# Split point of the third query/key projection unit around the first head's score matmuls on TensorE

A Trainium2 kernel in raw Bass, reviewed for correctness before it was run.

## The reference

~~~python
import math
import jax, jax.numpy as jnp
from jax import lax
import numpy as np
D_MODEL = 1024
BATCH = 1
SEQ = 512
DEPTH = 1
N_HEADS = 8
HEAD_DIM = 64
V_DIM = 2 * HEAD_DIM
QK_WIDTH = N_HEADS * 2 * HEAD_DIM
ATTN_WIDTH = N_HEADS * V_DIM
Q_BLOCK = 128
SSM_WIDTH = D_MODEL // 2
SSM_GROUP = 16
SSM_GROUPS = SSM_WIDTH // SSM_GROUP
SSM_STATE = 64
DT_MIN = 1e-3
DT_MAX = 1e-1
D_FF = 4 * D_MODEL
N_BUCKETS = 32
MAX_DISTANCE = 128
EPS = 1e-6
IN_WIDTH = 2 * QK_WIDTH + ATTN_WIDTH + SSM_WIDTH + 2 * D_MODEL
SPLITS = [QK_WIDTH, 2 * QK_WIDTH, 2 * QK_WIDTH + ATTN_WIDTH,
          2 * QK_WIDTH + ATTN_WIDTH + SSM_WIDTH,
          2 * QK_WIDTH + ATTN_WIDTH + SSM_WIDTH + D_MODEL]
kernel_name = 'hybrid_diffattn_s5_gated_block'
def rmsnorm(x, g):
    xf = x.astype(jnp.float32)
    y = xf * lax.rsqrt(jnp.mean(xf * xf, axis=-1, keepdims=True) + EPS)
    return (y * g.astype(jnp.float32)).astype(x.dtype)
def lambda_init_fn(layer):
    return 0.8 - 0.6 * math.exp(-0.3 * layer)
def t5_bucket(rel):
    n = jnp.maximum(rel, 0)
    max_exact = N_BUCKETS // 2
    is_small = n < max_exact
    large = max_exact + (jnp.log(jnp.maximum(n, 1).astype(jnp.float32) / max_exact)
                         / math.log(MAX_DISTANCE / max_exact)
                         * (N_BUCKETS - max_exact)).astype(jnp.int32)
    large = jnp.minimum(large, N_BUCKETS - 1)
    return jnp.where(is_small, n, large)
def diff_attention(q, k, v, rel_bias, lam, subln_g, lam_init):
    b, l = q.shape[0], q.shape[1]
    nb = l // Q_BLOCK
    q = q.reshape(b, l, N_HEADS, 2, HEAD_DIM).transpose(0, 2, 3, 1, 4)
    k = k.reshape(b, l, N_HEADS, 2, HEAD_DIM).transpose(0, 2, 3, 1, 4)
    v = v.reshape(b, l, N_HEADS, V_DIM).transpose(0, 2, 1, 3)
    q_blocks = q.reshape(b, N_HEADS, 2, nb, Q_BLOCK, HEAD_DIM).transpose(3, 0, 1, 2, 4, 5)
    k_pos = jnp.arange(l)
    scale = HEAD_DIM ** -0.5
    def one_block(args):
        q_blk, i = args
        q_pos = i * Q_BLOCK + jnp.arange(Q_BLOCK)
        rel = q_pos[:, None] - k_pos[None, :]
        bias = rel_bias[t5_bucket(rel)].astype(jnp.float32).transpose(2, 0, 1)
        s = jnp.einsum('bhmqd,bhmkd->bhmqk', q_blk, k).astype(jnp.float32) * scale
        s = s + bias[None, :, None]
        s = jnp.where((rel >= 0)[None, None, None], s, -jnp.inf)
        p = jax.nn.softmax(s, axis=-1)
        w = p[:, :, 0] - lam * p[:, :, 1]
        return jnp.einsum('bhqk,bhkv->bhqv', w.astype(v.dtype), v)
    o = lax.map(one_block, (q_blocks, jnp.arange(nb)))
    o = o.transpose(1, 0, 3, 2, 4).reshape(b, l, N_HEADS, V_DIM)
    o = rmsnorm(o, subln_g) * (1.0 - lam_init)
    return o.reshape(b, l, ATTN_WIDTH)
def _complex_affine_combine(e1, e2):
    a1r, a1i, b1r, b1i = e1
    a2r, a2i, b2r, b2i = e2
    ar = a2r * a1r - a2i * a1i
    ai = a2r * a1i + a2i * a1r
    br = a2r * b1r - a2i * b1i + b2r
    bi = a2r * b1i + a2i * b1r + b2i
    return (ar, ai, br, bi)
def s5_ssm(u, a_re, a_im, log_dt, b_re, b_im, c_re, c_im, d_skip):
    bsz, l = u.shape[0], u.shape[1]
    uf = u.astype(jnp.float32).reshape(bsz, l, SSM_GROUPS, SSM_GROUP)
    dt = jnp.exp(log_dt.astype(jnp.float32))[:, None]
    ar = a_re.astype(jnp.float32)
    ai = a_im.astype(jnp.float32)
    mag = jnp.exp(ar * dt)
    lb_re = mag * jnp.cos(ai * dt)
    lb_im = mag * jnp.sin(ai * dt)
    nr = lb_re - 1.0
    ni = lb_im
    den = ar * ar + ai * ai
    cr = ((nr * ar + ni * ai) / den)[..., None]
    ci = ((ni * ar - nr * ai) / den)[..., None]
    br = b_re.astype(jnp.float32)
    bi = b_im.astype(jnp.float32)
    bb_re = cr * br - ci * bi
    bb_im = cr * bi + ci * br
    bu_re = jnp.einsum('blgh,gph->blgp', uf, bb_re)
    bu_im = jnp.einsum('blgh,gph->blgp', uf, bb_im)
    lam_re = jnp.broadcast_to(lb_re, bu_re.shape)
    lam_im = jnp.broadcast_to(lb_im, bu_im.shape)
    _, _, s_re, s_im = lax.associative_scan(
        _complex_affine_combine, (lam_re, lam_im, bu_re, bu_im), axis=1)
    y = (jnp.einsum('blgp,ghp->blgh', s_re, c_re.astype(jnp.float32))
         - jnp.einsum('blgp,ghp->blgh', s_im, c_im.astype(jnp.float32))
         + d_skip.astype(jnp.float32).reshape(SSM_GROUPS, SSM_GROUP) * uf)
    return y.reshape(bsz, l, SSM_WIDTH).astype(u.dtype)
def setup_inputs(seed: int = 0) -> dict:
    key = jax.random.key(seed)
    ks = jax.random.split(key, 24)
    f32 = jnp.float32
    nrm = lambda k, shape, s: jax.random.normal(k, shape, f32) * s
    n_idx = jnp.arange(SSM_STATE, dtype=f32)
    a_re = -0.5 + nrm(ks[9], (DEPTH, SSM_GROUPS, SSM_STATE), 0.01)
    a_im = math.pi * n_idx[None, None, :] + nrm(ks[10], (DEPTH, SSM_GROUPS, SSM_STATE), 0.01)
    log_dt = jax.random.uniform(ks[11], (DEPTH, SSM_GROUPS), f32,
                                math.log(DT_MIN), math.log(DT_MAX))
    b_scale = (0.5 / SSM_GROUP) ** 0.5
    c_scale = (0.5 / SSM_STATE) ** 0.5
    return {
        'x': jax.random.normal(ks[0], (BATCH, SEQ, D_MODEL), f32),
        'g_mix': 1.0 + nrm(ks[1], (DEPTH, D_MODEL), 0.02),
        'w_in': nrm(ks[2], (DEPTH, D_MODEL, IN_WIDTH), D_MODEL ** -0.5),
        'lambda_q1': nrm(ks[3], (DEPTH, HEAD_DIM), 0.1),
        'lambda_k1': nrm(ks[4], (DEPTH, HEAD_DIM), 0.1),
        'lambda_q2': nrm(ks[5], (DEPTH, HEAD_DIM), 0.1),
        'lambda_k2': nrm(ks[6], (DEPTH, HEAD_DIM), 0.1),
        'subln_g': 1.0 + nrm(ks[7], (DEPTH, V_DIM), 0.02),
        'rel_bias': nrm(ks[8], (N_BUCKETS, N_HEADS), 0.5),
        'ssm_a_re': a_re,
        'ssm_a_im': a_im,
        'ssm_log_dt': log_dt,
        'ssm_b_re': nrm(ks[12], (DEPTH, SSM_GROUPS, SSM_STATE, SSM_GROUP), b_scale),
        'ssm_b_im': nrm(ks[13], (DEPTH, SSM_GROUPS, SSM_STATE, SSM_GROUP), b_scale),
        'ssm_c_re': nrm(ks[14], (DEPTH, SSM_GROUPS, SSM_GROUP, SSM_STATE), c_scale),
        'ssm_c_im': nrm(ks[15], (DEPTH, SSM_GROUPS, SSM_GROUP, SSM_STATE), c_scale),
        'ssm_d': nrm(ks[16], (DEPTH, SSM_WIDTH), 1.0),
        'w_glu': nrm(ks[17], (DEPTH, SSM_WIDTH, 2 * D_MODEL), SSM_WIDTH ** -0.5),
        'w_out': nrm(ks[18], (DEPTH, D_MODEL, D_MODEL), D_MODEL ** -0.5),
        'g_mlp': 1.0 + nrm(ks[19], (DEPTH, D_MODEL), 0.02),
        'w1': nrm(ks[20], (DEPTH, D_MODEL, D_FF), D_MODEL ** -0.5),
        'w2': nrm(ks[21], (DEPTH, D_FF, D_MODEL), D_FF ** -0.5),
        'g_final': 1.0 + nrm(ks[22], (D_MODEL,), 0.02),
    }
def reference(x, g_mix, w_in, lambda_q1, lambda_k1, lambda_q2, lambda_k2, subln_g,
              rel_bias, ssm_a_re, ssm_a_im, ssm_log_dt, ssm_b_re, ssm_b_im,
              ssm_c_re, ssm_c_im, ssm_d, w_glu, w_out, g_mlp, w1, w2, g_final):
    for layer in range(DEPTH):
        h = rmsnorm(x, g_mix[layer])
        proj = h @ w_in[layer]
        q, k, v, u, gate_a, gate_s = jnp.split(proj, SPLITS, axis=-1)
        lam_init = lambda_init_fn(layer)
        lam = (jnp.exp(jnp.sum(lambda_q1[layer].astype(jnp.float32) * lambda_k1[layer].astype(jnp.float32)))
               - jnp.exp(jnp.sum(lambda_q2[layer].astype(jnp.float32) * lambda_k2[layer].astype(jnp.float32)))
               + lam_init)
        attn = diff_attention(q, k, v, rel_bias, lam, subln_g[layer], lam_init)
        y = s5_ssm(u, ssm_a_re[layer], ssm_a_im[layer], ssm_log_dt[layer],
                   ssm_b_re[layer], ssm_b_im[layer], ssm_c_re[layer], ssm_c_im[layer],
                   ssm_d[layer])
        z = jax.nn.gelu(y) @ w_glu[layer]
        z_val, z_gate = jnp.split(z, 2, axis=-1)
        ssm = z_val * jax.nn.sigmoid(z_gate)
        mixed = jax.nn.sigmoid(gate_a) * attn + jax.nn.sigmoid(gate_s) * ssm
        x = x + mixed @ w_out[layer]
        h = rmsnorm(x, g_mlp[layer])
        x = x + jnp.square(jax.nn.relu(h @ w1[layer])) @ w2[layer]
    return rmsnorm(x, g_final)
_drawn_inputs = setup_inputs
def setup_inputs(seed=0):
    import zlib
    import numpy as np
    out = dict(_drawn_inputs(seed))
    spreads = {}
    factors = {'g_mix': 3.236,
     'lambda_q1': 4.753,
     'lambda_k1': 3.451,
     'lambda_q2': 64.0,
     'subln_g': 6.199,
     'ssm_a_re': 64.0,
     'ssm_a_im': 41.16,
     'ssm_log_dt': 42.32,
     'ssm_b_re': 58.2,
     'ssm_b_im': 59.416,
     'ssm_c_re': 58.232,
     'ssm_c_im': 57.76,
     'g_mlp': 3.324,
     'g_final': 7.929}
    for name, (base, spread) in spreads.items():
        noise = np.random.default_rng([zlib.crc32(name.encode()), seed]).standard_normal(out[name].shape)
        drawn = base * np.exp(spread * noise) if base else spread * noise
        out[name] = __import__('jax').numpy.asarray(drawn.astype(out[name].dtype))
    for name, factor in factors.items():
        out[name] = (out[name] * factor).astype(out[name].dtype)
    return out
~~~

## The kernel before

This version passed the check below.

Parts that the change does not touch are left out, as marked.

~~~python
import math
from contextlib import ExitStack
import numpy as np
import concourse.bass as bass
from concourse import mybir
from concourse.alu_op_type import AluOpType as ALU
ACT = mybir.ActivationFunctionType
F32 = mybir.dt.float32
F32R = mybir.dt.float32r
P = 128
SEQ, D_MODEL = 512, 1024
N_HEADS, HEAD_DIM, V_DIM = 8, 64, 128
SSM_WIDTH, SSM_GROUP, SSM_GROUPS, SSM_STATE = 512, 16, 32, 64
D_FF = 4096
N_BUCKETS, MAX_DISTANCE = 32, 128
EPS = 1e-6
LAM_INIT = 0.8 - 0.6 * math.exp(-0.3 * 0)
MASKED = -1e30
TOK = SEQ // P
KT = D_MODEL // P
UT = SSM_WIDTH // P
PAIRS = SSM_GROUPS // 2
CHUNK = 8
CHUNKS = SEQ // CHUNK
TAPS = 2 * CHUNK - 1
BIAS_W = 640
FIRST_LO = 512
SKEW = 32
BLOCKS = N_HEADS * TOK
RING = 4
U_SSM, U_V, U_GA, U_QK, U_GS, U_GLU, U_OUT, U_MLP = 0, 4, 12, 20, 36, 44, 52, 60
U_BT, U_TAPS, U_DRIVE = 10, 13, 15
CHUNKS_FF, UPS, TILES = 4, 8, 4
PRODUCTS = 7
STEPS = UPS + 2 * PRODUCTS
N_UNITS = U_MLP + STEPS * CHUNKS_FF
A11, A12, A22, S1, S2, S3, S4 = range(7)
ORDER = (A11, A12, S2, S1, S3, S4, A22)
PLUS = 10
LAST_FF = CHUNKS_FF - 1
COL_Q, COL_K, COL_V, COL_U, COL_GA, COL_GS = 0, 1024, 2048, 3072, 3584, 4608
B_SCORE, B_WT, B_O, B_QK, B_GATE, B_Y, B_S, B_T = 0, 2, 3, 4, 5, 7, 4, 4
# ... lines 43 to 50 left out
def build(nc, x, g_mix, w_in, lambda_q1, lambda_k1, lambda_q2, lambda_k2, subln_g, rel_bias,
# ... lines 52 to 63 left out
    def sem(name):
        return ctx.enter_context(nc.semaphore(name))
# ... lines 66 to 72 left out
    V = sb("V", [P, TOK, D_MODEL])
    u_sb = sb("u_sb", [P, TOK, SSM_WIDTH])
    u_nat = sb("u_nat", [P, CHUNK, PAIRS, SSM_GROUP])
    BT = sb("BT", [P, PAIRS, 2, P])
    UTc = sb("UTc", [P, PAIRS, P])
    CL = sb("CL", [P, 2, PAIRS, CHUNK + 1, SSM_GROUP])
    S = sb("S", [P, 2, PAIRS, CHUNKS])
# ... lines 80 to 123 left out
    BL = sb("BL", [P, PAIRS, 2, CHUNK, SSM_GROUP], offset=at["mixA"])
# ... lines 125 to 162 left out
    ps = ctx.enter_context(nc.psum_tensor("ps", [P, 8, 512], F32))
    g1_col, g2_col, d_col = cols[:, 0:KT], cols[:, KT:2 * KT], cols[:, 2 * KT:2 * KT + UT]
    u_dram = nc.dram_tensor("u_dram", [SEQ, SSM_WIDTH], F32, kind="Internal").ap()
    y_dram = nc.dram_tensor("y_dram", [SEQ, SSM_WIDTH], F32, kind="Internal").ap()
    taps_dram = nc.dram_tensor("taps_dram", [SSM_WIDTH, TAPS * SSM_GROUP], F32, kind="Internal").ap()
    frow_dram = nc.dram_tensor("frow_dram", [N_HEADS, SKEW, BIAS_W], F32, kind="Internal").ap()
# ... lines 169 to 228 left out
    NATS = 3 * 12
# ... lines 230 to 281 left out
    HI_HI, LO_HI, HI_LO = range(3)
    SCORE_ORDER = ((2, 0, 0), (2, 1, 0), (2, 0, 1), (2, 1, 1), (2, 0, 2), (2, 1, 2),
# ... lines 284 to 440 left out
    N_PRM, N_CONST, N_COLS = 3, 13, 3
# ... lines 442 to 508 left out
    def _(act):
# ... lines 510 to 628 left out
        def exps(n):
            L = P * (n % TOK + 1)
# ... lines 631 to 635 left out
        def copy_wT(n):
            L = P * (n % TOK + 1)
# ... lines 638 to 847 left out
    def _(dve):
# ... lines 849 to 854 left out
        TT, TS, STT = nc.vector.tensor_tensor, nc.vector.tensor_scalar, nc.vector.scalar_tensor_tensor
# ... lines 856 to 909 left out
        BIG = 1.5 * 2.0 ** 23
# ... lines 911 to 964 left out
        M_MAG, M_COS, M_SIN, M_CR, M_CI = (mag[:, k, :] for k in range(5))
# ... lines 966 to 1148 left out
        def pre(n):
            h, i = n // TOK, n % TOK
            L = P * (i + 1)
# ... lines 1152 to 1162 left out
        def post(n):
            L = P * (n % TOK + 1)
# ... lines 1165 to 1443 left out
    def _(pe):
# ... lines 1445 to 1474 left out
        COPIED = {0: 0, 1: 1, 2: 2, 3: 3, 4: 4, 5: 5, 6: 6, 8: 7}
        ADDED = {7: 0, 9: 1, 10: 2, 11: 3}
# ... lines 1477 to 1548 left out
                    mm.then_inc(u_ready, 1)
        def turn_prm():
            pe.wait_ge(prm_ready, 1)
            pe.wait_ge(u_copied, 1)
            for n, row in enumerate((4, 5, 6, 15, 16)):
                mm = nc.tensor.transpose(ps[:, 4, PAIRS * n:PAIRS * n + PAIRS], prm[:, row, :],
                                         ident[0:PAIRS, 0:PAIRS])
            mm.then_inc(prm_turned, 1)
        def bias_row():
            pe.wait_ge(consts_in, 16 * N_CONST)
            pe.wait_ge(u_copied, 3)
            nc.tensor.matmul(ps[0:N_HEADS, 5, :], rb[:, :], oneh[:, 0:512], start=True, stop=True)
            nc.tensor.matmul(ps[0:N_HEADS, 6, 0:BIAS_W - 512], rb[:, :], oneh[:, 512:BIAS_W], start=True,
                             stop=True).then_inc(frow_mm, 1)
        def turn_c():
            for ri in range(2):
                if ri == 0:
                    pe.wait_ge(prm_copied, 1)
                else:
                    pe.wait_ge(frow_out, 2)
                for ut in range(UT):
                    mm = nc.tensor.transpose(ps[:, 4 + ri, P * ut:P * ut + P],
                                             c_nat[:, ri, ut, :, :].rearrange("p a s -> p (a s)"), ident[:, :])
                mm.then_inc(c_turned, 1)
        def turn_u():
            pe.wait_ge(u_paired, 1)
            for n in range(UT):
                if n == 0:
                    pe.wait_ge(frow_out, 2)
                elif n == 1:
                    pe.wait_ge(u_copied, TOK)
                else:
                    pe.wait_ge(c_packed, 2 * n - 2)
                for j in range(4):
                    mm = nc.tensor.transpose(ps[:, ut_bank(n), P * j:P * j + P], u_pairs[:, 4 * n + j, :, :].rearrange("p t h -> p (t h)"),
                                             ident[:, :])
                mm.then_inc(ut_turned, 1)
        def turn_bl(ri):
            pe.wait_ge(BL_done, ri + 1)
            for n in range(UT):
                if ri:
                    pe.wait_ge(bt_copied, n + 1)
                else:
                    pe.wait_ge(ut_copied, UT)
                for j in range(4):
                    mm = nc.tensor.transpose(ps[:, B_S + n, P * j:P * j + P],
                                             BL[:, 4 * n + j, ri, :, :].rearrange("p t h -> p (t h)"), ident[:, :])
                mm.then_inc(bt_turned, 1)
        def kernel_taps():
            pe.wait_ge(bb_spread, 4)
            pe.wait_ge(CL_done, 2)
            pe.wait_ge(bt_copied, UT + 1)
            for i in range(PAIRS):
                q, b = i % 4, i // 4
                for ri in range(2):
                    mm = nc.tensor.matmul(ps[32 * q:32 * q + 32, B_S, P * b:P * b + P], bbd[:, ri, i, :],
                                          CL[:, ri, i, 0:CHUNK, :].rearrange("p t h -> p (t h)"),
                                          start=(ri == 0), stop=(ri == 1), tile_position=(0, 32 * q))
            mm.then_inc(taps_mm, 1)
        def drive():
            pe.wait_ge(bt_copied, 2 * UT)
            pe.wait_ge(taps_set, 1)
            for ri in range(2):
                for i in range(PAIRS):
                    for g2 in range(2):
                        half = slice(64 * g2, 64 * g2 + 64)
                        mm = nc.tensor.matmul(ps[half, B_S + 2 * ri + i // 8, 64 * (i % 8):64 * (i % 8) + 64],
                                              BT[:, i, ri, half], UTc[:, i, half], start=True, stop=True,
                                              tile_position=(0, 64 * g2))
                mm.then_inc(drive_mm, 1)
        def readouts(b):
            if b == 0:
                pe.wait_ge(S_turned, 64)
                pe.wait_ge(CL_kept, 2)
                pe.wait_ge(CL_crossed, 32)
                pe.wait_ge(toep_in, 16 * CHUNK)
            pe.wait_ge(score_read, 2 * TOK * (b + 1))
            for i in range(4 * b, 4 * b + 4):
                for g2 in range(2):
                    half = slice(64 * g2, 64 * g2 + 64)
                    nc.tensor.matmul(ps[half, B_Y, P * (i % 4):P * (i % 4) + P], UTc[:, i, half],
                                     toep[:, 2 * i + g2, :], start=True, stop=False, tile_position=(0, 64 * g2))
                for g2 in range(2):
                    half = slice(64 * g2, 64 * g2 + 64)
                    mm = nc.tensor.matmul(ps[half, B_Y, P * (i % 4):P * (i % 4) + P], Sx[:, g2, i, :],
                                          CLx[:, g2, i, :], start=False, stop=True, tile_position=(0, 64 * g2))
            mm.then_inc(y_mm, 1)
        def turn_y():
            pe.wait_ge(y_ordered, TOK)
            pe.wait_ge(y_copied, UT)
            for k in range(UT):
                if turn_y_bank(k) in (B_QK, B_GATE):
                    pe.wait_ge(nat_copied, 5 * TOK)
                else:
                    pe.wait_ge(score_read, 2 * BLOCKS)
                for t in range(TOK):
                    rows = y_rows[:, t, 4 * k:4 * k + 4, :, :].rearrange("p i g h -> p (i g h)")
                    mm = nc.tensor.transpose(ps[:, turn_y_bank(k), P * t:P * t + P], rows, ident[:, :])
                mm.then_inc(y_turned, 1)
        for u in range(U_V, U_QK):
            row_unit_mm(u, (u - U_V) // 4, (u - U_V) % 4, 4, hT_hi, hT_lo, None, 0)
            if u == U_V:
                turn_prm()
                bias_row()
            if u == U_V + 1:
                turn_c()
            if u == U_V + 3:
                turn_u()
            if u == U_BT:
                turn_bl(0)
            if u == U_BT + 1:
                turn_bl(1)
            if u == U_TAPS:
                kernel_taps()
            if u == U_DRIVE:
                drive()
        def qk_part(v, ks):
            u = U_QK + v
            if ks[0] == 0:
                pe.wait_ge(w_lo_done, u + 1)
                if v == 1:
                    pe.wait_ge(nat_copied, 3 * TOK + 1)
                elif v % 2:
                    pe.wait_ge(qk_lo_done, v - 1)
                    pe.wait_ge(score_read, 2 * TOK * (v // 2 - 1) + 4)
                elif v:
                    pe.wait_ge(qk_lo_done, v - 1)
                    if v >= 4:
                        pe.wait_ge(wT_copied, TOK * (v // 2 - 1))
                else:
                    pe.wait_ge(drive_read, 4)
            mm = col_mm(u, qk_bank(v), ks)
            if ks[-1] == KT - 1:
                unit_done(mm)
        for v in range(2):
            qk_part(v, range(KT))
        def scores(h):
            if h == 0:
                pe.wait_ge(nat_copied, 4 * TOK)
                pe.wait_ge(qk_lo_done, 2)
            else:
                pe.wait_ge(qk_copied, 2 * h + 2)
                pe.wait_ge(score_read, 2 * TOK * h)
            for i, m, part in SCORE_ORDER:
                if (i, m, part) == (2, 0, LO_HI):
                    pe.wait_ge(qk_lo_done, 2 * h + 1)
                if (i, m, part) == (2, 0, HI_LO):
                    pe.wait_ge(qk_lo_done, 2 * h + 2)
                if (i, m, part) == (1, 1, HI_HI):
                    pe.wait_ge(first_map, h + 1)
                if (i, m, part) == (TOK - 1, 1, HI_HI) and 1 <= h <= UT:
                    pe.wait_ge(y_copied, h)
                rows = slice(HEAD_DIM * m, HEAD_DIM * m + HEAD_DIM)
                q = qk_lo(0, h) if part == LO_HI else q_hi[:, h % 2, :]
                k = qk_lo(1, h) if part == HI_LO else k_hi[:, h % 2, :]
                mm = nc.tensor.matmul(score_place(TOK * h + i, m), q[rows, P * i:P * i + P], k[rows, 0:P * (i + 1)],
                                      start=(part == HI_HI), stop=(part == HI_LO))
                if (i, m, part) == (1, 0, HI_LO):
                    mm.then_inc(first_map, 1)
                if (i, m, part) == (0, 0, HI_LO):
                    mm.then_inc(score_ready, 1)
            mm.then_inc(score_ready, 3)
        def turn_w(n):
            pe.wait_ge(att_step, 3 * n + 3)
            i = n % TOK
            if paired(n) and i == TOK - 1:
                pe.wait_ge(qk_lo_done, 2 * (n // TOK) + 3)
            elif n and not (paired(n) and i == 1):
                pe.wait_ge(wT_copied, n)
            c0 = P if paired(n) and i == 1 else 0
            for j in range(i + 1):
                mm = nc.tensor.transpose(ps[:, turned_bank(n), c0 + P * j:c0 + P * j + P], Pm[:, n % 2, 0, P * j:P * j + P],
                                         ident[:, :])
            mm.then_inc(wT_ready, 1)
        def pv(n):
            h, i = n // TOK, n % TOK
            pe.wait_ge(wT_copied, n + 1)
            if i == 0 and h:
                pe.wait_ge(o_gated, TOK * h)
            for j in range(i + 1):
                mm = nc.tensor.matmul(ps[:, B_O, P * i:P * i + P], wT[:, n % 2, P * j:P * j + P],
                                      V[:, j, V_DIM * h:V_DIM * h + V_DIM], start=(j == 0), stop=(j == i))
            mm.then_inc(pv_done, 1)
        def gate_tile(t):
            nat_free(4, t)
            for r in range(4):
                u = U_GS + r
                pe.wait_ge(w_lo_done, u + 1)
                for k2 in range(2):
                    k = 2 * r + k2
                    tc_, wc = slice(P * t, P * t + P), slice(512 * k2, 512 * k2 + 512)
                    mm = mm3(ps[:, gate_bank(4, t), :], hT_hi[:, k, tc_], hT_lo[:, k, tc_], w_hi[:, u % RING, wc],
                             w_lo[:, u % RING, wc], k == 0, k == KT - 1)
                if t == TOK - 1:
                    unit_done(mm)
            if t < TOK - 1:
                mm.then_inc(nat_ready, 1)
        for h in range(N_HEADS - 1):
            a = TOK * h
            if h == 0:
                qk_part(2, range(0, 2))
            scores(h)
            if h:
                pv(a - 2)
                pv(a - 1)
            qk_part(2 * h + 2, range(0 if h else 2, KT))
            turn_w(a)
            turn_w(a + 1)
            qk_part(2 * h + 3, range(KT))
            pv(a)
            pv(a + 1)
            turn_w(a + 2)
            turn_w(a + 3)
            if h < UT:
                readouts(h)
        for n in range(TOK * (N_HEADS - 1), BLOCKS):
            if n % TOK == 0:
                scores(N_HEADS - 1)
                pv(n - 2)
                pv(n - 1)
            gate_tile(n % TOK)
            if n % TOK:
                pv(n - 1)
            turn_w(n)
        row_unit_mm(U_GS + 4, 5, 0, 4, hT_hi, hT_lo, None, 0, range(0, 1))
        pv(BLOCKS - 1)
        row_unit_mm(U_GS + 4, 5, 0, 4, hT_hi, hT_lo, None, 0, range(1, 2))
        turn_y()
        for u in range(U_GS + 4, U_GLU):
            row_unit_mm(u, 5, u - U_GS - 4, 4, hT_hi, hT_lo, None, 0, range(2, TOK) if u == U_GS + 4 else range(TOK))
        for u in range(U_GLU, U_OUT):
            n = u - U_GLU
            row_unit_mm(u, 6 + n // 2, n % 2, 2, gT_hi, gT_lo, gT_lo_done, 0)
            if n == 5:
                turn(1, range(0, 4), mixA, mixed_done, 16)
        for u in range(U_OUT, U_MLP):
            n = u - U_OUT
            if n == 1:
                row_unit_mm(u, 10, 1, 4, hT_hi, hT_lo, hT_lo_done, KT, range(0, 2))
                turn(1, range(4, 8), mixA, mixed_done, 32)
                row_unit_mm(u, 10, 1, 4, hT_hi, hT_lo, hT_lo_done, KT, range(2, TOK))
            else:
                row_unit_mm(u, 10 + n // 4, n % 4, 4, hT_hi, hT_lo, hT_lo_done, KT)
            if n == 6:
                turn(2, range(0, 4), x2, nat_added, 3 * TOK)
        def spread_rstd():
            pe.wait_ge(diag_set, 1 + TOK)
            for t in range(TOK):
                mm = nc.tensor.matmul(ps[:, 2, P * t:P * t + P], ones[:, :], diag[:, t, :], start=True, stop=True)
            mm.then_inc(rstd_spread, 1)
        def up(c, n):
            u, bank = up_unit(c, n), up_bank(c, n)
            pe.wait_ge(w_lo_done, u + 1)
            if c == 0 and n < 4:
                pe.wait_ge(hT_lo_done, 2 * KT + (3, 4, 5, 6)[n])
            elif c == 0:
                pe.wait_ge(f_relu, (0, 0, 0, 0, 1, 2, 5, 6)[n])
            elif n < 2:
                pe.wait_ge(plus_done, PLUS * (c - 1) + 9 + n)
            else:
                pe.wait_ge(f_relu, UPS * c + n - 1)
            for k in range(KT):
                if c == 0 and n == 0:
                    if k == 4:
                        turn(2, range(4, 8), x2, nat_added, 4 * TOK)
                    pe.wait_ge(hT_lo_done, 2 * KT + k + 1)
                w = slice(P * k, P * k + P)
                mm = mm3(ps[:, bank, :], w_hi[:, u % RING, w], w_lo[:, u % RING, w], hT_hi[:, k, :], hT_lo[:, k, :],
                         k == 0, k == KT - 1)
            unit_done(mm)
        def product(c, j):
            op = ORDER[j]
            if j:
                pe.wait_ge(f_lo_done, 3 * TILES * c + (11 if j == 1 else 12))
            for t in range(2):
                bank, rows = product_bank(c, j, t), slice(P * t, P * t + P)
                if c == 0 and j in (0, 2, 4):
                    if j == 0:
                        pe.wait_ge(f_relu, 3 + t)
                    elif j == 2:
                        pe.wait_ge(rows_rstd_set, 1)
                    else:
                        pe.wait_ge(hT_lo_done, 2 * KT + t + 1)
                if j == 1:
                    pe.wait_ge(f_relu, UPS * c + 7 + t)
                elif j == 3:
                    pe.wait_ge(plus_done, PLUS * c + 1 + t)
                elif j == 5 and c < LAST_FF:
                    pe.wait_ge(plus_done, PLUS * c + 4 + 2 * t)
                elif j == 5:
                    pe.wait_ge(p1_joined, t + 1)
                    pe.wait_ge(whole_set, t + 1)
                elif j == 6 and c < LAST_FF:
                    pe.wait_ge(plus_done, PLUS * c + 7 + t)
                elif j == 6:
                    pe.wait_ge(p6_joined, t + 1)
                for i in range(2):
                    u = product_unit(c, j, i)
                    if t == 0:
                        pe.wait_ge(w_lo_done, u + 1)
                    for k2 in range(2):
                        q, w = 2 * i + k2, slice(512 * k2, 512 * k2 + 512)
                        if j == 0 and t == 0:
                            pe.wait_ge(f_lo_done, 3 * (TILES * c + q) + 1)
                        ends = j in (1, 3, 5, 6) or c == LAST_FF
                        begins = q == 0 and (j in (1, 3, 5, 6) or c == 0)
                        mm = mm3(ps[:, bank, :], fa_hi[:, op, q, rows], fa_lo[:, op, q, rows],
                                 w_hi[:, u % RING, w], w_lo[:, u % RING, w], begins, ends and q == TILES - 1)
                    if t == 1:
                        unit_done(mm)
                if t == 0:
                    mm.then_inc(nat_ready, 1)
        for c in range(CHUNKS_FF):
            for n in range(UPS):
                up(c, n)
                if c == 0 and n == 1:
                    spread_rstd()
            for j in range(PRODUCTS):
                product(c, turn_of(c, j))
    ctx.close()
_INS = ['x', 'g_mix', 'w_in', 'lambda_q1', 'lambda_k1', 'lambda_q2', 'lambda_k2', 'subln_g', 'rel_bias',
        'ssm_a_re', 'ssm_a_im', 'ssm_log_dt', 'ssm_b_re', 'ssm_b_im', 'ssm_c_re', 'ssm_c_im', 'ssm_d',
        'w_glu', 'w_out', 'g_mlp', 'w1', 'w2', 'g_final']
def kernel(**inputs):
    import concourse.bacc as bacc
    from concourse.bass_utils import run_bass_kernel_spmd
    nc = bacc.Bacc("TRN2", target_bir_lowering=False, num_devices=1)
    arrays, args = {}, []
    given = {name: np.ascontiguousarray(inputs[name]) for name in _INS}
    given["onehot"] = bucket_onehot()
    for name, a in given.items():
        arrays[f"in_{name}"] = a
        ap = nc.dram_tensor(f"in_{name}", a.shape, mybir.dt.from_np(a.dtype), kind="ExternalInput").ap()
        args.append(ap[0] if name in ("w_in", "w_glu", "w_out", "w1", "w2") else ap)
    out = nc.dram_tensor("out", (1, SEQ, D_MODEL), F32, kind="ExternalOutput").ap()
    build(nc, *args, out)
    r = run_bass_kernel_spmd(nc, [arrays], core_ids=[0])
    return r.results[0]["out"]
~~~

## The change

The projection unit `qk_part(2, ...)` is issued in two pieces around `scores(0)`, so that TensorE has work while the first head's operands are still being split into high and low parts. The change moves one more of its eight contraction steps ahead of the scores: three before and five after. This should fill more of the wait at the start of head 0. The sums, their order within the unit, and the later heads are meant to stay as they were.

~~~diff
--- before.py
+++ after.py
@@ -1745,14 +1745,14 @@
                 mm.then_inc(nat_ready, 1)
         for h in range(N_HEADS - 1):
             a = TOK * h
             if h == 0:
-                qk_part(2, range(0, 2))
+                qk_part(2, range(0, 3))
             scores(h)
             if h:
                 pv(a - 2)
                 pv(a - 1)
-            qk_part(2 * h + 2, range(0 if h else 2, KT))
+            qk_part(2 * h + 2, range(0 if h else 3, KT))
             turn_w(a)
             turn_w(a + 1)
             qk_part(2 * h + 3, range(KT))
             pv(a)
~~~

## The check

The check is the build for the chip, then a run in the instruction-level simulator with its race detector on. The run must end, and the outputs must be finite and agree with the reference within bounds. The ways it can end:

A. it passes
B. a data race: two accesses to the same memory (SBUF, PSUM or DRAM) that nothing orders, a PSUM bank conflict among them
C. a semaphore race: a wait that different increments can meet, or an increment or clear that is not ordered with a wait and can change what the wait sees
D. deadlock or hang: instructions wait on each other for ever, whether the build finds the cycle, the simulator stops, or the run times out
E. NaN or inf turns up in an output or on the way
F. wrong values: finite, but they differ from the reference by more than the check allows
G. a read of memory that was never written or still holds another tile's data, or an access out of bounds
H. the build refuses the kernel: no space, an operand or instruction that the hardware rules do not allow, or a check of the builder such as low-precision accumulation
I. the chip stops the program with an error

## The review, before the run

**What moves.** Only TensorE's instruction order changes. The k = 2 step of unit `U_QK + 2` = 22 now precedes `scores(0)` instead of following it. No wait or increment is added or removed, and no other engine's program changes.

**Coverage of the contraction.**
- At h = 0 the two calls cover k = 0, 1, 2 and then `range(3, KT)` = 3..7. That is eight steps, each taken once.
- For h ≥ 1, `0 if h else 3` still gives 0, so the unit runs whole as before.
- Both literals changed together, so no step is doubled or dropped.

**Waits inside `qk_part`.**
- They sit under `if ks[0] == 0`, so the first piece still takes them: `w_lo_done` at 23, then `qk_lo_done` at v − 1 = 1. The `wT_copied` wait is for v ≥ 4 only.
- The second piece starts at 3, so it takes none, just as the piece starting at 2 took none.
- `w_lo_done` counts whole units, so 23 covers the k = 2 weight columns along with k = 0 and 1.

**Completion.** `if ks[-1] == KT - 1` is false for the first piece (last k = 2) and true for the second (last k = 7). `unit_done(mm)` therefore fires once, after the last matmul of the unit, at the same place in the stream. The weight slot 22 % 4 = 2 cannot be released early.

**Did the moved step need a wait that `scores(0)` supplies?** This is the main suspicion.
- At h = 0 `scores` waits on `nat_copied` 16, `qk_lo_done` 2 (then 1 and 2 again, already met) and `first_map` 1. The `y_copied` wait needs h ≥ 1.
- The moved step reads weight slot 2, covered above. It also reads the k = 2 column of `hT_hi`/`hT_lo`, which earlier projections and units 20 and 21 have already used in full.
- It writes `qk_bank(2)`, which k = 0 already writes in this position after `qk_lo_done` ≥ 1. Any conflict on that bank would have existed in the passing version.

**Open accumulation group across the scores.**
- The group already stayed open across `scores(0)`. A score matmul with `start` in the same bank and quadrants would have cleared its written bits and lost k = 0 and 1 before the change.
- Since that version passed, the score banks are distinct from `qk_bank(2)`. Holding one more partial step changes nothing, and the PSUM rule is still met.

**Deadlock.** The moved matmuls carry no wait of their own in the code shown. The first piece's waits concern units 20 and 22, neither of which needs `score_ready`. TensorE reaches the scores three matmuls later, on the three-product pattern, and nothing there becomes circular. `first_map` is incremented by TensorE itself before it is waited on.

**Ordering seen by other engines.** `score_ready` now follows more TensorE work, which can only add order. `unit_done` for unit 22 still follows the scores. The semaphore totals are identical.

**Numerics.** Steps enter the same bank in the same k order, with the start at k = 0 and the stop at k = 7. The fp32 result should be bit-identical. No operand shape or dtype changes, and no new memory is read.

**Least trusted place.** `col_mm(u, qk_bank(v), ks)` is not shown. If it took k in pairs, or set start from `ks[0]`, an odd split could matter. The start case is closed, because the earlier 2/6 split would already have restarted the group at k = 2. Pairing would be odd for a column unit: `up` walks the same ring layout one k at a time with `slice(P * k, P * k + P)`. A per-k wait inside `col_mm` could only concern `hT` or the weights, both long since ready.

Chances: A 96%, B 1%, C 0.5%, D 0.5%, E 0.3%, F 1%, G 0.3%, H 0.3%, I 0.1%.

Forecast: A

## The result

The version passed the check. It also gave the right result on a Trainium2 chip.

## An earlier try

An earlier version of this change failed with a data race:

~~~text
PsumBankConflict: PSUM bank conflict (core 0): PE WRITE(ps) and the earlier DVE READ(ps) both use PSUM bank 0, partitions 0-31, and nothing orders them: the earlier instruction is DVE instruction #230 and engine PE is only synchronized with DVE instructions through #229. Two engines may not access one 2048-byte PSUM bank within the same 32-partition quadrant at the same time, reads included and whether or not their bytes overlap (here partitions 0-127 on DVE and 0-127 on PE): the bank is one single-ported RAM per partition and the hardware does not arbitrate. On trn2 the NEFF runs to completion and NRT reports TRAINIUM_NC_ERROR_TYPE_PSUM_COLLISION (NRT_EXEC_COMPLETED_WITH_ERR, code 1004), a colliding read can return corrupted data and a colliding Activation or DVE write is mostly dropped; measured for every pairing of a PE write, an Activation read or write and a DVE read or write in one block, clean across quadrants and across banks. Order the two with a semaphore wait, or put them on different banks. (neuron-cc's scheduler fences such pairs, in a pass concourse does not run; Tile serializes the accesses to each PSUM bank.)
[cut]
~~~

From that version to this one:

~~~diff
--- before.py
+++ after.py
@@ -1679,19 +1679,19 @@
                     pe.wait_ge(drive_read, 4)
             mm = col_mm(u, qk_bank(v), ks)
             if ks[-1] == KT - 1:
                 unit_done(mm)
         for v in range(2):
             qk_part(v, range(KT))
         def scores(h):
             if h == 0:
                 pe.wait_ge(nat_copied, 4 * TOK)
-                pe.wait_ge(qk_copied, 2)
+                pe.wait_ge(qk_lo_done, 2)
             else:
                 pe.wait_ge(qk_copied, 2 * h + 2)
                 pe.wait_ge(score_read, 2 * TOK * h)
             for i, m, part in SCORE_ORDER:
                 if (i, m, part) == (2, 0, LO_HI):
                     pe.wait_ge(qk_lo_done, 2 * h + 1)
                 if (i, m, part) == (2, 0, HI_LO):
                     pe.wait_ge(qk_lo_done, 2 * h + 2)
                 if (i, m, part) == (1, 1, HI_HI):
@@ -1740,24 +1740,24 @@
                     mm = mm3(ps[:, gate_bank(4, t), :], hT_hi[:, k, tc_], hT_lo[:, k, tc_], w_hi[:, u % RING, wc],
                              w_lo[:, u % RING, wc], k == 0, k == KT - 1)
                 if t == TOK - 1:
                     unit_done(mm)
             if t < TOK - 1:
                 mm.then_inc(nat_ready, 1)
         for h in range(N_HEADS - 1):
             a = TOK * h
             if h == 0:
-                qk_part(2, range(0, 2))
+                qk_part(2, range(0, 3))
             scores(h)
             if h:
                 pv(a - 2)
                 pv(a - 1)
-            qk_part(2 * h + 2, range(0 if h else 2, KT))
+            qk_part(2 * h + 2, range(0 if h else 3, KT))
             turn_w(a)
             turn_w(a + 1)
             qk_part(2 * h + 3, range(KT))
             pv(a)
             pv(a + 1)
             turn_w(a + 2)
             turn_w(a + 3)
             if h < UT:
                 readouts(h)
~~~

## Which parts matter

Each of these was run through the same check:

- the change without its part at lines 1749 to 1749 (from `qk_part(2, range(0, 2))`) of the kernel before: gave wrong values ("output 0 (1, 512, 1024): relative error 3.175e-01 (under 2e-2 is asked for); farthest at (0, 5, 150): -11.549805641174316 for 10.870003700256348")
- the change without its part at lines 1754 to 1754 (from `qk_part(2 * h + 2, range(0 if h else 2, KT))`) of the kernel before: gave wrong values ("output 0 (1, 512, 1024): relative error 2.703e-01 (under 2e-2 is asked for); farthest at (0, 319, 301): 15.549386978149414 for -2.4027657508850098")

## Why

**Each contraction step enters the sum once.** At h = 0, `qk_part(2, range(0, 3))` issues k = 0, 1, 2. `qk_part(2 * h + 2, range(0 if h else 3, KT))` then issues k = 3 to 7. For h ≥ 1 the lower bound is still 0, so the unit runs whole.

The two literals must match, and the runs with a part left out show it from both sides.
- With the first call at `range(0, 2)` and the second starting at 3, k = 2 is never added. That run gave a relative error of 3.175e-01.
- With the first call at `range(0, 3)` and the second starting at 2, k = 2 is issued twice. That run gave 2.703e-01.

Both were reported as wrong values. The code explains why no semaphore notices: the waits depend on `ks[0] == 0` and `unit_done` on `ks[-1] == KT - 1`, so any split taken in order waits once and signals once.

**The moved step's waits.** The first piece waits for `w_lo_done` at U_QK + 2 + 1 = 23 and `qk_lo_done` at 1. The second piece takes none of the waits in `qk_part`. The k = 2 step used to sit behind `scores(0)` and now has only the first piece's waits, along with TensorE's earlier ones. The race detector accepted that. The code agrees: `w_lo_done` is waited on by unit number, and units 20 and 21 have already run over `range(KT)`.

**The open PSUM group.** The group in `qk_bank(2)` begins at k = 0 and stays open while `scores(0)` starts its own groups. The Trainium skill's PSUM page states that a starting matmul clears the written bits of its whole bank in the quadrants it touches. A score matmul in the same bank and quadrants would therefore lose the partial sum. The 2/6 split held a group open in the same way and passed, and so does the 3/5 split.

**The wait at the head of `scores(0)`.** The unchanged line `pe.wait_ge(qk_lo_done, 2)` matters too, as the earlier try shows. The earlier try had `pe.wait_ge(qk_copied, 2)` there and the split at 2. By the diffs shown, it differs from the kernel before only in that wait. The kernel before passed, so the wait alone decides the race.

The tool named a TensorE write to bank 0 against an earlier VectorE read of bank 0, with TensorE synchronized through VectorE instruction #229 but not #230. The order of the score matmuls fits the gap. `SCORE_ORDER` opens with (2, 0, 0) and (2, 1, 0), both HI_HI. The later `pe.wait_ge(qk_lo_done, 2 * h + 2)` applies only at (2, 0, HI_LO). With `qk_copied` at the top, for at least those opening matmuls `qk_lo_done` had been waited on only up to 1, by `qk_part(2)`.

The likely unordered read is VectorE's low-part computation for projection 1, still reading a bank that the scores overwrite. Waiting for `qk_lo_done` 2 before the first score matmul closes it. In the code shown, one more contraction step ahead of the scores brings no wait of its own, so it adds delay, not order.

**Not settled.** `qk_bank`, `score_place` and the VectorE instruction #230 are not printed, so the identity of that read is an inference. The earlier try's wait together with the 3/5 split was not run. Whether the move saves time is not shown.

## On a chip

This version also gave the right result on a Trainium2 chip, so the values are not left open, but neither result says whether the move made the kernel faster. The Trainium skill's PSUM page describes a bank collision as accesses at the same time, which the hardware does not arbitrate. Accesses that nothing orders may miss each other in one run, so the evidence that they are ordered is the race detector's pass rather than one correct chip run.

## The review in hindsight

The forecast was right. The deciding step was the coverage count: "eight steps, each taken once", with "Both literals changed together, so no step is doubled or dropped." The two runs with a part left out confirm that either literal alone gives wrong values. The argument from the old 2/6 split to the open accumulation group also holds.

One question was left unasked, though this change did not need the answer, since the wait is unchanged and the kernel before passed with it. The review checked `qk_bank(2)` against the score banks but did not ask what protects the banks of projections 0 and 1 from the first score matmuls. It listed "`qk_lo_done` 2 (then 1 and 2 again, already met)" as a plain count. The earlier try shows this wait keeps TensorE off bank 0 while VectorE still reads it. The later per-part waits in `scores`, set beside the two HI_HI entries that open `SCORE_ORDER`, would have raised the question of why it stands at the top. "Least trusted place" went to `col_mm`, a fair choice, since it is not printed and takes the changed range.

## What to carry to other kernels

When an accumulation is split into two calls around other work, check that the ranges join exactly: here a gap or an overlap of one step passed every semaphore and appeared only as wrong values. Check also that the waits and the completion signal are tied to the first and last step rather than to the call. Before reusing a PSUM bank, check that every earlier access to it by another engine is ordered before the new write, not merely one copy out of it: in the earlier try, waiting on `qk_copied` in place of `qk_lo_done` was enough for the race detector to report a bank conflict.
